# A change to a kernel

A Trainium2 kernel in raw Bass. Each change is traced through the code before it is run; then its result is given, and at the end why.

## The inputs

From the reference program:

~~~python
D_MODEL = 1024
BATCH = 1
SEQ = 128
DEPTH = 2
DEC_BATCH = 1
DEC_SEQ = 512
PAST_LEN = 128
GRID_W = 64
HEAD_DIM = 64
DA_HEADS = 4
DA_WIDTH = DA_HEADS * 2 * HEAD_DIM
NA_HEADS = 8
NA_WIDTH = NA_HEADS * HEAD_DIM
NA_ROWS_MAX = 8
NA_COLS = 16
NA_QUERY_COLS = 16
IN_COLS = 3 * DA_WIDTH + 3 * NA_WIDTH + 2 * D_MODEL
ROPE_BASE = 10000.0
ROPE_PAIRS = HEAD_DIM // 4
QUERY_BLOCK = 128
N_EXPERTS = 16
N_GROUPS = 4
EXPERTS_PER_GROUP = N_EXPERTS // N_GROUPS
TOP_K = 2
D_EXPERT = 256
N_MOD = 6
EPS = 1e-6
kernel_name = "hybrid_diffattn_natten_moe_dit_step"
~~~

The reference program's inputs, by name, type and shape:

~~~text
x_prompt: float32 [1, 128, 1024]
x_sample: float32 [1, 512, 1024]
cache_da_k: float32 [1, 2, 2, 4, 128, 64]
cache_da_v: float32 [1, 2, 4, 128, 128]
cache_na_k: float32 [1, 2, 8, 128, 64]
cache_na_v: float32 [1, 2, 8, 128, 64]
c: float32 [1, 1024]
c_ctx: float32 [1024]
w_mod: float32 [2, 1024, 6144]
b_mod: float32 [2, 6144]
g_norm1: float32 [2, 1024]
g_norm2: float32 [2, 1024]
w_in: float32 [2, 1024, 5120]
g_q_da: float32 [2, 64]
g_k_da: float32 [2, 64]
g_q_na: float32 [2, 64]
g_k_na: float32 [2, 64]
lam_q1: float32 [2, 64]
lam_k1: float32 [2, 64]
lam_q2: float32 [2, 64]
lam_k2: float32 [2, 64]
g_subln: float32 [2, 128]
rpb: float32 [2, 8, 15, 31]
w_br_a: float32 [2, 512, 1024]
w_br_b: float32 [2, 512, 1024]
w_out: float32 [2, 1024, 1024]
w_router: float32 [1024, 16]
b_router: float32 [16]
w_gate: float32 [2, 16, 1024, 256]
w_up: float32 [2, 16, 1024, 256]
w_down: float32 [2, 16, 256, 1024]
~~~

## The kernel

This version passes the check below. Parts that the changes do not touch are left out, as marked.

~~~python
from contextlib import ExitStack
from itertools import count
import numpy as np
import concourse.bass as bass
from concourse import mybir
ALU = mybir.AluOpType
ACT = mybir.ActivationFunctionType
F32, F32R, BF16, F16, I32 = (mybir.dt.float32, mybir.dt.float32r, mybir.dt.bfloat16, mybir.dt.float16,
                              mybir.dt.int32)
AX = mybir.AxisListType
P = 128
D = 1024
DEPTH = 2
NT = 5
KC = D // P
# ... lines 16 to 81 left out
MOD_GROUPS = 3
# ... lines 83 to 96 left out
def program(nc, w_stream, w_moe, x_in, c_cols, params, b_mod2, vecs, g_norm2, da_kc, da_vc, na_kc, na_vc, na_bias,
# ... lines 98 to 100 left out
    with ctx:
        ring_base = (nc.sbuf_base + 63) // 64 * 64
        top = [ring_base]
        def at(name, shape, dt, kb=None):
            size = int(np.prod(shape[1:])) * (2 if dt == BF16 else 4)
            if kb is None:
                off = top[0]
                top[0] += (size + 31) // 32 * 32
            else:
                off = area + int(kb * 1024)
                assert int(kb * 1024) + size <= AREA_KB * 1024, name
            return nc.alloc_sbuf_tensor_at(name, shape, dt, offset=off)
# ... lines 113 to 122 left out
        hT_hi = at("hT_hi", [P, KC, NT * P], F32R)
        hT_lo_off = top[0]
        hT_lo = at("hT_lo", [P, KC, NT * P], F32R)
        def in_lo(name, shape, dt, kb):
            return nc.alloc_sbuf_tensor_at(name, shape, dt, offset=hT_lo_off + int(kb * 1024))
        xT_hi = in_lo("xT_hi", [P, KC, P], F32R, 0)
        xT_lo = in_lo("xT_lo", [P, KC, P], F32R, 4)
        xT = in_lo("xT", [P, KC, P], F32, 0)
# ... lines 131 to 135 left out
        ident = at("ident", [P, P], F32)
# ... lines 137 to 141 left out
        wr = at("wr", [P, KC, N_EXP], F32)
# ... lines 143 to 147 left out
        c_raw = at("c_raw", [P, KC, 2], F32)
        c_act = at("c_act", [P, KC, 32], F32)
        modrow = at("modrow", [P, 512], F32)
# ... lines 151 to 168 left out
        n0 = at("n0", [P, 8], F32)
        nr = at("nr", [P, 8], F32)
# ... lines 171 to 181 left out
        in_tile = at("in_tile", [P, 2, NT], F32)
        tile_at = at("tile_at", [P, 2, NT], F32)
        inv_i = at("inv_i", [P, MOE_TILES], I32)
        slot_f = at("slot_f", [P, 2, NT], F32)
        slot_i = at("slot_i", [P, 2, NT], I32)
        n_tiles = at("n_tiles", [P, N_EXP], F32)
        end_t = at("end_t", [P, N_EXP], F32)
        base_s = at("base_s", [P, N_EXP], F32)
        base1 = at("base1", [P, N_EXP], F32)
        ecmp = at("ecmp", [P, N_OVER, N_EXP], F32)
        etab_f = at("etab_f", [P, N_OVER], F32)
        etab = at("etab", [P, N_OVER], I32)
        area = (top[0] + 63) // 64 * 64
        AREA_KB = 94
        assert area + AREA_KB * 1024 <= nc.sbuf_usable_end, (area, nc.sbuf_usable_end)
        sel = at("sel", [P, NT, N_EXP], F32, 92)
        gsel = at("gsel", [P, NT, N_EXP], F32, 92.3125)
        nb = at("nb", [P, N_EXP, N_EXP], F32, 92.625)
        rc_f = at("rc_f", [P, NRC], F32, 92)
        lam_p = at("lam_p", [P, 2 * HD], F32, 93)
# ... lines 202 to 208 stand in the diff
        sh = at("sh", [P, 2, D], F32, 48)
        gn = at("gn", [P, D], F32, 56)
        hrow = at("hrow", [P, NT, D], F32, 60)
        h2T = [at(f"h2T{i}", [P, KC, P], F32, kb) for i, kb in enumerate((56, 84))]
        qT = at("qT", [P, 4, NT * P], F32, 0)
        kT = at("kT", [P, 4, NKEYS], F32, 10)
        v = at("v", [P, 6, 512], F32, 22)
        v_sh = at("v_sh", [P, 3, 512], F32, 34)
        o_a = at("o_a", [P, NT, 512], F32, 40)
        stg = at("stg", [P, 2, NT, 512], F32, 50)
        sq = at("sq", [P, 2, 512], F32, 70)
        rt1 = at("rt1", [P, 512], F32, 74)
        rt2 = at("rt2", [P, 512], F32, 76)
        e_da = at("e_da", [P, 2, 2, 640], F32, 74)
        a_da = at("a_da", [P, 2, 640], F32, 84)
        pT = at("pT", [P, 2, 5, P], F32, 89)
        oTb_hi = at("oTb_hi", [P, 4, NT * P], F32R, 50)
        oTb_lo = at("oTb_lo", [P, 4, NT * P], F32R, 60)
        bias_na = at("bias_na", [P, 2, 2, WKEYS], F32, 74)
        s_na = at("s_na", [P, 2, WKEYS], F32, 80)
# ... lines 229 to 262 left out
        ps = ctx.enter_context(nc.psum_tensor("ps", [P, 8, 512], F32))
        ps_flat = ps[:].rearrange("p b n -> p (b n)")
        class Signal:
            def __init__(self, name, n, m=0, unit=1, start=0):
                self.sem, self.name, self.n, self.m, self.unit, self.start = sem(name), name, n, m, unit, start
                self.layer = (n + m * MOE_TILES) * unit
            def at(self, l, k, i=None):
                val = l * self.layer + ((k + 1) * self.unit + self.start)
                return val if i is None else val + self.n * self.unit + i * (self.m * self.unit)
        W_USES = [SLOT_USES[s] if s < SLOTS else 0 for s in range(MSLOTS)]
        loaded = [Signal(f"w_loaded{s}", W_USES[s] + BASE_USES, 0, 16) for s in range(MSLOTS)]
        is_hi = Signal("w_hi", len(SPLITS))
        is_lo = Signal("w_lo", len(SPLITS))
        used = [Signal(f"w_used{s}", W_USES[s] + BASE_USES, 0, 1, 1) for s in range(MSLOTS)]
        o_loaded = [Signal(f"o_loaded{s}", N_OVER, 0, 16) for s in range(MU)]
        o_used = Signal("o_used", N_OVER * MU)
        s_const = sem("const_loaded")
        s_x = sem("x_loaded")
        s_zero = sem("zeros_ready")
        s_cact = sem("silu_c")
        s_cond = sem("cond_loaded")
        p_loaded = [sem(f"p_loaded{i}") for i in range(KC // 2)]
        p_used = sem("p_used")
        s_tri = sem("tri_cast")
        s_modini = sem("mod_bias")
        dve_chain = Signal("dve_chain", 0)
        act_chain = Signal("act_chain", ACT_CHAIN)
        m_loaded = [Signal(f"m_loaded{i}", 2 * KC, 0, 16) for i in range(2)]
        m_used = [Signal(f"m_used{i}", 2 * KC, 0, 1, 1) for i in range(2)]
        h_uses = [len(range(b, KC, 3)) for b in range(3)]
        h_loaded = [Signal(f"h_loaded{b}", h_uses[b], 0, 32) for b in range(3)]
        h_used = [Signal(f"h_used{b}", h_uses[b]) for b in range(3)]
# ... lines 295 to 301 stand in the diff
        h_hi = Signal("h_hi", 2 * NT)
        h_lo = Signal("h_lo", 2 * NT)
        root_in = Signal("root_in", 2 * NT)
        root_out = Signal("root_out", 2 * NT)
        y1_scaled = Signal("y1_scaled", NT)
        gate_done = Signal("gate_done", len(GATES) * (NT - 1))
        sg_ready = Signal("sg_ready", N_GATES)
        sg_stored = [Signal(f"sg_stored{b}", N_GATES // 2, 0, 16) for b in range(2)]
        sg_loaded = [Signal(f"sg_loaded{i}", 1, 0, 16) for i in range(len(BRANCHES))]
        modrow_ready = Signal("modrow_ready", MOD_GROUPS)
        mod_stored = Signal("mod_stored", 2 * (MOD_GROUPS - 1), 0, 16)
        par_loaded = Signal("par_loaded", 1, 0, 16)
        nmod_loaded = Signal("norm_mod_loaded", 3, 0, 16)
        shift_loaded = Signal("shift_loaded", 2, 0, 16)
        gate_loaded = Signal("gate_loaded", 4, 0, 16)
        lam_sum = Signal("lam_sum", 1)
        lam_exp = Signal("lam_exp", 1)
        xsq_done = Signal("xsq_done", 3 * NT)
        rs_in = Signal("rs_in", 5)
        rs_out = Signal("rs_out", 5)
        h_ready = Signal("h_ready", NT)
# ... lines 323 to 412 left out
        rows_f = lambda t: Y1[t][:].rearrange("p (a b) -> p a b", b=P)
# ... lines 414 to 420 left out
        def _(sp):
            for s in range(MSLOTS):
                sp.sem_inc(used[s].sem, 1)
            for i in range(2):
                sp.sem_inc(m_used[i].sem, 1)
            for kc in range(KC):
                for i in range(2):
                    sp.dma_start(raw_p[2 * kc + i][:], w_stream[0, NU + 2 * kc + i]).then_inc(p_loaded[kc // 2], 16)
            for i in range(KC // 2):
                sp.wait_ge(p_loaded[i], 64)
            for l in range(DEPTH):
                def mod_pair(g, p):
                    n = (g - 1) * KC + p
                    if l >= 1 and n == 0:
                        sp.wait_ge(h_used[0].sem, h_used[0].at(l - 1, h_uses[0] - 1))
                    for i in range(2):
                        sp.wait_ge(m_used[i].sem, m_used[i].at(l, n - 1))
                        sp.dma_start(raw_m[i][:], w_stream[l, NU + MOD_UNITS * g + 2 * p + i]).then_inc(m_loaded[i].sem, 16)
                def head_pair(p):
                    if l + 1 == DEPTH:
                        return
                    b = p % 3
                    if p == 0:
                        for i in range(2):
                            sp.wait_ge(m_used[i].sem, m_used[i].at(l, 2 * KC - 1))
                    if p == 1:
                        sp.wait_ge(mixed_ready.sem, mixed_ready.at(l, NT - 1))
                    if p == 2:
                        sp.wait_ge(tr_done.sem, tr_done.at(l, TR_NO[("m", NT - 1, 1)]))
                    if p >= 3:
                        sp.wait_ge(h_used[b].sem, h_used[b].at(l, p // 3 - 1))
                    for i in range(2):
                        sp.dma_start(raw_h[b][i][:], w_stream[l + 1, NU + 2 * p + i]).then_inc(h_loaded[b].sem, 16)
                for u in range(NU):
                    s = uslot[u]
                    sp.wait_ge(used[s].sem, used[s].at(l, u // SLOTS - 1))
# ... lines 457 to 467 stand in the diff
                    if u0 + SLOTS < u < u0 + SLOTS + KC:
                        mod_pair(2, u - u0 - SLOTS)
                    if u == FIRST[("w_out", 0)]:
                        head_pair(0)
                    if u == NU - 3:
                        head_pair(1)
                        head_pair(2)
                head_pair(3)
                def weights(n, first, last):
                    for k in range(first, last):
                        w = mslot(n, k)
                        sp.wait_ge(used[w].sem, used[w].at(l, mload(n, k) - 1))
                        sp.dma_start(raw[w][:], w_moe[l, SCHED[n][1], k]).then_inc(loaded[w].sem, 16)
                def over_weights(j):
                    e = sp.value_load(etab[0:1, j:j + 1], min_val=0, max_val=N_EXP - 1)
                    for k in range(MU):
                        if j >= 1:
                            sp.wait_ge(o_used.sem, o_used.at(l, (j - 1) * MU + k))
                        sp.dma_start(over[k][:].rearrange("p (a b) -> p a b", b=512),
                                     w_moe[l, e, k]).then_inc(o_loaded[k].sem, 16)
# ... lines 488 to 496 left out
                for p in range(6, KC):
# ... lines 498 to 514 left out
        def _(po):
# ... lines 516 to 521 left out
            for dst, src in ((ident[:], consts[0]), (tri_f[:], consts[1]),
# ... lines 523 to 529 left out
            for l in range(DEPTH):
                def store_mod(g):
                    po.wait_ge(modrow_ready.sem, modrow_ready.at(l, g))
                    for cond in range(2):
                        po.dma_start(mod_d[l, cond, g * 2048:(g + 1) * 2048].rearrange("(j n) -> j n", n=512),
                                     modrow[cond:P:32, :], accum_op=ALU.add).then_inc(mod_stored.sem, 16)
# ... lines 536 to 549 left out
                po.wait_ge(hx_done.sem, hx_done.at(l, 2 * NT - 1))
# ... lines 551 to 604 left out
                po.wait_ge(mod_stored.sem, mod_stored.at(l, 3))
# ... lines 606 to 642 left out
                for t in range(NT):
                    for j, dst in enumerate((Y1[t], Y2[t])):
# ... lines 645 to 650 left out
            for s in (kv_out, mod_stored, h2_stored, y_stored[0], y_stored[1], sg_stored[0], sg_stored[1]):
# ... lines 652 to 654 left out
        def _(act):
# ... lines 656 to 659 left out
            for l in range(DEPTH):
                def split_hi(s, n):
                    act.wait_ge(loaded[s].sem, loaded[s].at(l, n))
                    act.activation(hi[s][:], raw[s][:], ACT.Copy).then_inc(is_hi.sem, 1)
                def last_scale(t):
                    act.wait_ge(gathered[t].sem, gathered[t].at(l, 1))
                    act.activation(Y1[t][:], Y1[t][:], ACT.Copy, scale=w12[:, 0, t:t + 1]).then_inc(y1_scaled.sem, 1)
                def next_hi(w):
                    act.wait_ge(loaded[w].sem, loaded[w].at(l + 1, 0))
                    act.activation(hi[w][:], raw[w][:], ACT.Copy).then_inc(is_hi.sem, 1)
# ... lines 670 to 675 left out
                def gate(g):
# ... lines 677 to 681 left out
                    act.activation(sg_stage(g), ps[:, 7, :], ACT.Tanh, scale=0.5).then_inc(sg_ready.sem, 1)
                def rs_stage(k):
# ... lines 684 to 687 left out
                    act.activation(rs_0[:], rs_0[:], ACT.Exp, scale=-0.5).then_inc(rs_out.sem, 1)
                def evac(key, dst, scale=1.0):
# ... lines 690 to 693 left out
                    act.activation(dst, src, ACT.Copy, scale=scale).then_inc(tr_act.sem, 1)
# ... lines 695 to 699 left out
                    act.wait_ge(xsq_done.sem, xsq_done.at(l, (1 + c) * NT + t - 1))
                    act.activation(junk[:], x[:, t, c * 512:(c + 1) * 512], ACT.Square,
                                   accum_out=ssum[:, 8 * c + t:8 * c + t + 1]).then_inc(xsq_done.sem, 1)
                def mid_root(t):
                    act.wait_ge(root_in.sem, root_in.at(l, NT + t))
                    act.activation(n0[:, t:t + 1], nv[:, t:t + 1], ACT.Sqrt, scale=1.0 / D).then_inc(root_out.sem, 1)
                def mid_evac(t):
                    if t >= 2:
                        act.wait_ge(rt_done.sem, rt_done.at(l, t - 2))
                    for j in range(2):
                        evac(("h2", t, j), h2T[t % 2][:, 4 * j:4 * j + 4, :])
                def y1_scale(t):
                    act.wait_ge(gathered[t].sem, gathered[t].at(l - 1, 1))
                    act.activation(Y1[t][:], Y1[t][:], ACT.Copy, scale=w12[:, 0, t:t + 1]).then_inc(y1_scaled.sem, 1)
                def head_square(t):
                    if l == 0:
                        act.wait_ge(s_x, 16)
                    else:
                        act.wait_ge(x_ready.sem, x_ready.at(l - 1, t))
                    act.activation(Y2[t][:], x[:, t, :], ACT.Square, accum_out=xss[:, t:t + 1]).then_inc(xsq_done.sem, 1)
# ... lines 720 to 725 stand in the diff
                    for c in range(4):
                        ins = act.activation(f[:, c, :], ps[:, 5, c * P:(c + 1) * P], ACT.Identity,
                                             bias=col_shift(c, GI(t)), scale=col_scale(c, GI(t)))
                    ins.then_inc(hf_act.sem, 1)
                    act.wait_ge(hf_act.sem, hf_act.at(l, t))
                    act.activation(hT_hi[:, 0:4, t * P:(t + 1) * P], f[:, 0:4, :], ACT.Copy).then_inc(h_hi.sem, 1)
                    act.wait_ge(hf_dve.sem, hf_dve.at(l, t))
                    act.activation(hT_hi[:, 4:KC, t * P:(t + 1) * P], f[:, 4:KC, :], ACT.Copy).then_inc(h_hi.sem, 1)
                def qk_evac(first, b, t):
                    act.wait_ge(*sums(l, ("w_in", first + b), t))
                    e = (first // 3 * 2 + b) * NT + t
                    if e >= 2:
                        act.wait_ge(sum_ready.sem, sum_ready.at(l, e - 2))
                    if first == 3 and b == 0 and t == 0:
                        act.wait_ge(oss_done.sem, oss_done.at(l, NT - 1))
                        for i in range(2):
                            act.wait_ge(sg_stored[i].sem, sg_stored[i].at(l, N_GATES // 4 - 1))
                    if first == 3 and b == 1 and t == 0:
                        act.wait_ge(kv_out.sem, kv_out.at(l, 1))
                    act.activation(sq[:, t % 2, :], ps[:, t, :], ACT.Square)
                    act.activation(stg[:, b, t, :], ps[:, t, :], ACT.Copy).then_inc(pj_act.sem, 1)
                if l == 0:
                    for t in range(NT):
# ... lines 749 to 754 stand in the diff
                    head_evac(0)
                    unit_hi(2)
                    unit_hi(3)
                    for t in range(1, NT):
                        head_evac(t)
                        if t == 1:
                            unit_hi(4)
                            unit_hi(5)
                        qk_evac(0, 0, t - 1)
# ... lines 764 to 772 stand in the diff
                        head_evac(t)
                        if t + 1 < NT:
                            head_square(t + 1)
# ... lines 776 to 794 stand in the diff
                                    qk_evac(first, b, t)
                                continue
                            col = PROMPT if t == 0 else (t - 1) * P
# ... lines 798 to 803 stand in the diff
                                act.wait_ge(lam_sum.sem, lam_sum.at(l, 0))
                                act.activation(lam_e[:], lam_s[:], ACT.Exp).then_inc(lam_exp.sem, 1)
                        if b == 1:
                            if first == 0 and l >= 1:
                                act.wait_ge(x_spilled.sem, x_spilled.at(l - 1, 0))
                            for t in range(NT):
                                if t == 2:
                                    rs_stage(rs_k + 1)
                                evac((names[0], t), qT[:, :, t * P:(t + 1) * P])
                qkv(0, ("q", "k"), 0)
                def da_exp(i, m):
                    nk = P if DA_UNITS[i][0] == 0 else 640
                    act.wait_ge(mx_done.sem, mx_done.at(l, 2 * i + m))
                    if i >= 2:
                        act.wait_ge(cb_done.sem, cb_done.at(l, i - 2))
                    act.activation(e_da[:, i % 2, m, 0:nk], ps_flat[:, m * 1024:m * 1024 + nk],
                                   ACT.Exp, bias=neg_m[:, 2 * (i % 2) + m:2 * (i % 2) + m + 1],
                                   accum_out=z[:, 2 * (i % 2) + m:2 * (i % 2) + m + 1]).then_inc(ex_done.sem, 1)
                for i in range(len(DA_UNITS) + 2):
                    if i < len(DA_UNITS):
                        da_exp(i, 0)
# ... lines 825 to 834 left out
                    if i >= 2 and DA_UNITS[i - 2][1] == DA_HEADS - 1:
# ... lines 836 to 840 left out
                        act.activation(o_a[:, t, :], ps[:, 4, :], ACT.Copy).then_inc(oc_done.sem, 1)
# ... lines 842 to 856 left out
                for j in range(len(NA_UNITS) // 2 + 1):
# ... lines 858 to 862 left out
                    if j >= 1 and NA_UNITS[2 * j - 1][1] == NA_HEADS - 1:
                        t = NA_UNITS[2 * j - 1][0]
                        act.wait_ge(nav_done.sem, nav_done.at(l, t))
                        act.activation(oTb_hi[:, :, t * P:(t + 1) * P],
                                       ps[:, 4, :].rearrange("p (a b) -> p a b", b=P), ACT.Copy).then_inc(nob_hi.sem, 1)
# ... lines 868 to 897 left out
                act.activation(score[:].rearrange("p a b -> p (a b)"), ps[:, 0, 0:NT * N_EXP], ACT.Tanh,
                               scale=0.5).then_inc(tanh_done.sem, 1)
# ... lines 900 to 902 left out
                def x_in_act(n):
                    for j in range(2):
                        act.wait_ge(xt_done.sem, xt_done.at(l, 2 * n + j))
                        dst = xT_hi if IS_BASE[n] else xT
                        act.activation(dst[:, 4 * j:4 * j + 4, :],
                                       ps[:, 5 + j, :].rearrange("p (a b) -> p a b", b=P), ACT.Copy).then_inc(xt_act.sem, 1)
                def ys(n):
# ... lines 910 to 912 left out
                    act.activation(ysb[n % 2][:, 0:512], ps[:, 2, :], ACT.Copy).then_inc(y_act.sem, 1)
                x_in_act(0)
                for n in range(MOE_TILES):
# ... lines 916 to 928 left out
                    act.activation((hidT_hi if IS_BASE[n] else hidT)[:],
                                   ps[:, 7, 0:2 * P].rearrange("p (a b) -> p a b", b=P), ACT.Copy).then_inc(ht_act.sem, 1)
# ... lines 931 to 944 left out
        def _(dve):
# ... lines 946 to 954 left out
            for l in range(DEPTH):
                def step():
                    return next(steps)
                def chained(ins):
                    ins.then_inc(dve_chain.sem, 1)
                    return step()
                def after(n):
                    dve.wait_ge(dve_chain.sem, dve_chain.at(0, n))
# ... lines 963 to 974 left out
                def rs_stage(k, src, n, scale):
                    dve.tensor_scalar(rs_v[:, 0:n], src, scale, EPS, ALU.mult, ALU.add).then_inc(rs_in.sem, 1)
# ... lines 977 to 986 left out
                def lo_evac(key, dst_hi, dst_lo, scale=None):
# ... lines 988 to 990 left out
                    if scale is None:
                        dve.tensor_tensor(dst_lo, src, dst_hi.bitcast(F32), ALU.subtract).then_inc(tr_dve.sem, 1)
                    else:
                        dve.scalar_tensor_tensor(out=dst_lo, in0=src, scalar=scale, in1=dst_hi.bitcast(F32),
# ... lines 995 to 1004 left out
                def mid_modulate(t):
                    if t == 0:
                        dve.wait_ge(shift_loaded.sem, shift_loaded.at(l, 1))
                    after(chained(dve.scalar_tensor_tensor(out=hrow[:, t, :], in0=x[:, t, :], scalar=nr[:, t:t + 1],
                                                           in1=G[:, GI(t), :], op0=ALU.mult, op1=ALU.mult)))
                    dve.tensor_tensor(hrow[:, t, :], hrow[:, t, :], sh[:, GI(t), :], ALU.add).then_inc(h_ready.sem, 1)
                def head_rows(l):
                    if l >= 1:
                        dve.wait_ge(mod_stored.sem, mod_stored.at(l - 1, 3))
                        dve.wait_ge(h_used[(KC - 1) % 3].sem, h_used[(KC - 1) % 3].at(l - 1, (KC - 1) // 3))
                    else:
                        dve.wait_ge(p_used, KC)
                    dve.tensor_copy(modrow[:], ps[:, 7, :]).then_inc(modrow_ready.sem, 1)
                def head_vectors(l):
                    dve.wait_ge(vec_loaded.sem, vec_loaded.at(l, 0))
                    dve.wait_ge(mt_done.sem, mt_done.at(l, 0))
                    cols = ps[:, 1, :].rearrange("p (j g r) -> p j g r", g=4, r=32)[:, :, :, 0:2]
                    after(chained(dve.tensor_tensor(mT[:], cols, vec[:, 0:32].rearrange("p (j g r) -> p j g r", g=4, r=2),
                                                    ALU.add)))
                    dve.scalar_tensor_tensor(out=mT[:, :, 2:4, :], in0=mT[:, :, 2:4, :], scalar=1.0,
                                             in1=vec[:, 32:48].rearrange("p (j g r) -> p j g r", g=2, r=2),
                                             op0=ALU.add, op1=ALU.mult).then_inc(mt_ready.sem, 1)
                def mean_square(t):
                    dve.wait_ge(xsq_done.sem, xsq_done.at(l, t))
                    dve.tensor_scalar(nv[:, t:t + 1], xss[:, t:t + 1], 1.0 / D, EPS, ALU.mult, ALU.add).then_inc(root_in.sem, 1)
                def inverse_root(k, t):
                    c = slice(t, t + 1)
                    dve.wait_ge(root_out.sem, root_out.at(l, k * NT + t))
                    after(chained(dve.reciprocal(n0[:, c], n0[:, c])))
                    after(chained(dve.scalar_tensor_tensor(out=nr[:, c], in0=n0[:, c], scalar=n0[:, c], in1=nv[:, c],
# ... lines 1035 to 1045 stand in the diff
                        dve.wait_ge(mt_ready.sem, mt_ready.at(l, 0))
                    dve.wait_ge(hx_done.sem, hx_done.at(l, 2 * t + 1))
                    for c in range(4, KC):
                        ins = dve.tensor_scalar(f[:, c, :], ps[:, 6, (c - 4) * P:(c - 3) * P], col_scale(c, GI(t)),
                                                col_shift(c, GI(t)), ALU.mult, ALU.add)
                    ins.then_inc(hf_dve.sem, 1)
                def head_lo(t):
                    f = rows_f(t)
                    for j in range(2):
                        cs = slice(4 * j, 4 * j + 4), slice(t * P, (t + 1) * P)
                        dve.wait_ge(h_hi.sem, h_hi.at(l, 2 * t + j))
                        dve.tensor_tensor(hT_lo[:, cs[0], cs[1]], f[:, cs[0], :], hT_hi[:, cs[0], cs[1]].bitcast(F32),
                                          ALU.subtract).then_inc(h_lo.sem, 1)
                def head_sum(first, b, t):
                    dve.wait_ge(pj_act.sem, pj_act.at(l, (first + b) * NT + t))
                    dve.tensor_reduce(ssum[:, 8 * t:8 * t + 8],
                                      sq[:, t % 2, :].rearrange("p (h d) -> p h d", d=HD),
                                      AX.X, ALU.add).then_inc(sum_ready.sem, 1)
                def mix_rows(l, t):
                    dve.wait_ge(y1_scaled.sem, y1_scaled.at(l, t))
                    return chained(dve.scalar_tensor_tensor(out=Y1[t][:], in0=Y2[t][:], scalar=w12[:, 1, t:t + 1],
                                                            in1=Y1[t][:], op0=ALU.mult, op1=ALU.add))
                def gate_rows(l, t, n):
                    if t == 0:
                        dve.wait_ge(gate_loaded.sem, gate_loaded.at(l, 3))
                    after(n)
                    return chained(dve.tensor_tensor(Y1[t][:], Y1[t][:], gt[:, GI(t), :], ALU.mult))
                def add_rows(t, n):
                    after(n)
                    dve.tensor_tensor(x[:, t, :], x[:, t, :], Y1[t][:], ALU.add).then_inc(x_ready.sem, 1)
                if l == 0:
                    for t in range(NT):
# ... lines 1078 to 1085 stand in the diff
                    head_half(0)
                    unit_lo(1)
# ... lines 1088 to 1094 stand in the diff
                        if t == 1:
                            unit_lo(4)
                            unit_lo(5)
                        if t >= 2:
                            head_sum(0, 0, t - 2)
                else:
                    add_rows(0, gate_rows(l - 1, 0, mix_rows(l - 1, 0)))
                    for t in range(NT):
                        mean_square(t)
# ... lines 1104 to 1110 stand in the diff
                        head_lo(t)
                head_sum(0, 0, NT - 2)
                dve.wait_ge(par_loaded.sem, par_loaded.at(l, 0))
                for j in range(2):
                    q0, k0 = PAR["lam_q1"][0] + 64 * j, PAR["lam_k1"][0] + 64 * j
                    ins = dve.tensor_tensor_reduce(
                        out=lam_p[:, 64 * j:64 * j + 64], in0=par[:, q0:q0 + 64], in1=par[:, k0:k0 + 64], scale=1.0,
                        scalar=0.0, op0=ALU.mult, op1=ALU.add, accum_out=lam_s[:, j:j + 1])
                ins.then_inc(lam_sum.sem, 1)
                for n in ("gq_da", "gq_na"):
                    a, b = PAR[n]
                    after(chained(dve.tensor_scalar(par[:, a:b], par[:, a:b], HD ** -0.5, None, ALU.mult)))
                a, b = PAR["g_subln"]
                c0 = PAR["one_less"][0]
                after(chained(dve.tensor_scalar(gsub_s[:], par[:, a:b], par[:, c0:c0 + 1], None, ALU.mult)))
                head_sum(0, 0, NT - 1)
                def lam_stage():
                    dve.wait_ge(lam_exp.sem, lam_exp.at(l, 0))
                    c0 = PAR["lam_init"][0]
                    after(chained(dve.tensor_tensor(neg_lam[:], lam_e[:, 1:2], lam_e[:, 0:1], ALU.subtract)))
# ... lines 1131 to 1153 left out
                def qkv(first, names, rs_k, rotate):
                    for b in range(2):
                        u0 = FIRST[("w_in", first + b)]
# ... lines 1157 to 1159 left out
                        if u0 > 0:
                            for t in range(NT):
                                head_sum(first, b, t)
                        dve.wait_ge(sum_ready.sem, sum_ready.at(l, (first // 3 * 2 + b) * NT + NT - 1))
# ... lines 1164 to 1216 left out
                def na_max(i):
# ... lines 1218 to 1228 left out
                    dve.tensor_tensor_reduce(out=s_na[:, i % 2, :], in0=ps[:, i % 4, 0:WKEYS],
                                             in1=bias_na[:, j % 2, h % 2, :], scale=1.0, scalar=-3.0e38,
# ... lines 1231 to 1415 left out
                    if n >= 1:
                        ys(n - 1)
                    if n == 1 and l + 1 < DEPTH:
                        head_vectors(l + 1)
                    if IS_BASE[n]:
                        dve.wait_ge(ht_act.sem, ht_act.at(l, n))
                        dve.tensor_tensor(hidT_lo[:], ps[:, 7, 0:2 * P].rearrange("p (a b) -> p a b", b=P),
                                          hidT_hi[:].bitcast(F32), ALU.subtract).then_inc(ht_lo.sem, 1)
                    if n >= 1 and IS_BASE[n]:
                        moe_lo(n, 5)
                    if nxt is None and l + 1 < DEPTH:
                        for w in range(3):
                            next_lo(w)
                ys(MOE_TILES - 1)
                if l + 1 < DEPTH:
                    for w in range(3, SLOTS):
                        next_lo(w)
                else:
                    for t in range(NT):
                        add_rows(t, gate_rows(l, t, mix_rows(l, t)))
# ... lines 1436 to 1450 stand in the diff
                if kc % 2 == 0:
                    pe.wait_ge(p_loaded[kc // 2], 64)
                for i in range(2):
                    for j in range(2):
                        row = 64 * i + 32 * j
                        ins = pe.matmul(ps[row:row + 32, 7, :], c_act[:, kc, :], raw_p[2 * kc + i][:, j, :],
                                        start=(kc == 0), stop=(kc == KC - 1))
                ins.then_inc(p_used, 1)
                if kc == 5:
                    head_rows_in(0, 0)
            def head_columns(l):
                pe.wait_ge(modrow_ready.sem, modrow_ready.at(l, 0))
                for j in range(4):
                    ins = pe.transpose(ps[:, 1, j * P:(j + 1) * P], modrow[:, j * P:(j + 1) * P], ident[:])
                ins.then_inc(mt_done.sem, 1)
            head_columns(0)
            pe.wait_ge(s_tri, 1)
            for l in range(DEPTH):
                def mod_pair(g, kc):
                    if kc == 0 and g == 1:
                        pe.wait_ge(modrow_ready.sem, modrow_ready.at(l, 0))
                    if kc == 0 and g == 2:
                        pe.wait_ge(sg_ready.sem, sg_ready.at(l, N_GATES // 2 - 1))
                    n = (g - 1) * KC + kc
                    for i in range(2):
                        pe.wait_ge(m_loaded[i].sem, m_loaded[i].at(l, n))
                    for i in range(2):
                        for j in range(2):
                            row = 64 * i + 32 * j
                            ins = pe.matmul(ps[row:row + 32, 7, :], c_act[:, kc, :], raw_m[i][:, j, :],
                                            start=(kc == 0), stop=(kc == KC - 1))
                        ins.then_inc(m_used[i].sem, 1)
                def head_pair(p):
# ... lines 1484 to 1489 left out
                    for i in range(2):
                        for j in range(2):
                            row = 64 * i + 32 * j
                            ins = pe.matmul(ps[row:row + 32, 7, :], c_act[:, p, :], raw_h[b][i][:, j, :],
                                            start=(p == 0), stop=(p == KC - 1))
                    ins.then_inc(h_used[b].sem, 1)
                def transposes(key, srcs):
# ... lines 1497 to 1503 left out
                    for j, src in enumerate(srcs):
                        ins = pe.transpose(ps[:, 5 + n % 2, j * P:(j + 1) * P], src, ident[:])
# ... lines 1506 to 1508 left out
                def pass3(out, w_hi, w_lo, m_hi, m_lo, first, last):
                    pe.matmul(out, w_hi, m_hi, start=first, stop=False)
# ... lines 1511 to 1562 left out
                def gate_half(n):
                    g = n // 2
                    kind, t = GATES[g // NT], g % NT
                    if n % N_GATES == 0:
                        pe.wait_ge(modrow_ready.sem, modrow_ready.at(l, n // N_GATES + 1))
                    elif n % 2 == 0:
                        pe.wait_ge(sg_ready.sem, sg_ready.at(l, g - 1))
                    for k in (2 * (n % 2), 2 * (n % 2) + 1):
                        u = FIRST[kind] + k
                        s = uslot[u]
                        if t == 0:
                            pe.wait_ge(is_lo.sem, is_lo.at(l, SPLIT_NO["u", u]))
                        ins = unit_tile(ps[:, 7, :], u, k, KQ["w_in"], t, hT_hi, hT_lo)
                        if t == NT - 1:
                            ins.then_inc(used[s].sem, 1)
                        elif k == KQ["w_in"] - 1:
                            ins.then_inc(gate_done.sem, 1)
                def head_unit(k, t):
                    if k == 0:
                        pe.wait_ge(h_lo.sem, h_lo.at(l, 2 * t + 1))
                    if k == (1 if l == 0 else KQ["w_in"] - 1) and t + 1 < NT:
                        head_rows_in(l, t + 1)
                def qkv(first, names):
                    e = first // 3 * 2
# ... lines 1587 to 1600 stand in the diff
                        project(("w_in", first), hT_hi, hT_lo, after_unit=mods(0))
                    project(("w_in", first + 1), hT_hi, hT_lo, after_unit=mods(1))
                    def qk_transposes(k, t):
                        if k not in (0, 3):
                            return
                        b = k // 3
                        pe.wait_ge(qk_ready.sem, qk_ready.at(l, (e + b) * NT + t))
                        transposes((names[b], t), blocks(stg[:, b, t, :]))
                    project(("w_in", first + 2), hT_hi, hT_lo, before_tile=qk_transposes, after_unit=mods(2))
                    pe.wait_ge(tr_act.sem, tr_act.at(l, TR_NO[(names[1], NT - 1)]))
                    pe.wait_ge(pj_act.sem, pj_act.at(l, (first + 2) * NT + NT - 1))
                qkv(0, ("q", "k"))
                def da_scores(i):
                    t, h = DA_UNITS[i]
                    if (t, h) == (1, 0):
                        pe.wait_ge(ctx_k.sem, ctx_k.at(l, 0))
                        pe.wait_ge(ctx_v.sem, ctx_v.at(l, 0))
                    cs = slice(t * P, (t + 1) * P)
                    keys = slice(PROMPT, PROMPT + P) if t == 0 else slice(0, 512)
                    for m in range(2):
# ... lines 1621 to 1732 left out
                def router(t):
# ... lines 1734 to 1736 left out
                    for k in range(KC):
                        ins = pe.matmul(ps[:, 0, t * N_EXP:(t + 1) * N_EXP], h2T[t % 2][:, k, :], wr[:, k, :],
                                        start=(k == 0), stop=(k == KC - 1))
# ... lines 1740 to 1772 left out
                for p in range(5, KC):
                    head_pair(p)
                def x_transposes(n):
                    pe.wait_ge(xg_loaded[n % 2].sem, xg_loaded[n % 2].at(l, n // 2))
                    for j in range(2):
                        for q in range(4):
                            c = 4 * j + q
                            ins = pe.transpose(ps[:, 5 + j, q * P:(q + 1) * P], xg[n % 2][:, c * P:(c + 1) * P], ident[:])
                        ins.then_inc(xt_done.sem, 1)
                def gate_up(n):
# ... lines 1783 to 1788 left out
                    for k in range(4):
                        if IS_BASE[n]:
                            w = mslot(n, k)
                            pe.wait_ge(is_lo.sem, is_lo.at(l, msplit(n, k)))
                            for j in range(2):
                                kc = 2 * k + j
                                ins = pass3(ps[:, 0, :], xT_hi[:, kc, :], xT_lo[:, kc, :], hi[w][:, j, :], lo[w][:, j, :],
                                            kc == 0, kc == KC - 1)
                            ins.then_inc(used[w].sem, 1)
                        else:
                            pe.wait_ge(o_loaded[k].sem, o_loaded[k].at(l, SCHED[n][1]))
                            for j in range(2):
                                kc = 2 * k + j
                                ins = pe.matmul(ps[:, 0, :], xT[:, kc, :], over[k][:, j * 512:(j + 1) * 512],
                                                start=(kc == 0), stop=(kc == KC - 1))
# ... lines 1804 to 1826 left out
                def hid_transposes(n):
                    pe.wait_ge(hid_done.sem, hid_done.at(l, n))
                    for j in range(2):
                        ins = pe.transpose(ps[:, 7, j * P:(j + 1) * P], hid[:, j * P:(j + 1) * P], ident[:])
# ... lines 1831 to 1856 left out
def layouts(a):
# ... lines 1858 to 1879 left out
    c_cols = np.stack([a["c_ctx"], a["c"][0]]).reshape(2, KC, P).transpose(2, 1, 0)
# ... lines 1881 to 1898 left out
    wrt = a["w_router"].reshape(KC, P, N_EXP).transpose(1, 0, 2)
# ... lines 1900 to 1936 left out
~~~

## The check

Each version is built for the chip and then run in the instruction-level simulator with its race detector on. The run must end, and the outputs must be finite and agree with the reference within bounds. A version can fail by a data race, a semaphore race, a deadlock, NaN or inf, wrong values, a read of memory that it has not written, or a refusal by the build. The simulator fills memory that was never written with NaN and refuses most reads of bytes that still belong to an earlier tile.

## Change 1, to the kernel above

~~~diff
--- before.py
+++ after.py
@@ -202,7 +202,6 @@
         tri_f = at("tri_f", [P, P], F32, 48)
         x = at("x", [P, NT, D], F32, 0)
         gt = at("gt", [P, 2, D], F32, 20)
-        diag = [at(f"diag{i}", [P, P], F32, 48 + 0.5 * i) for i in range(4)]
         Y1 = [at(f"y1_{t}", [P, D], F32, kb) for t, kb in enumerate((36, 74, 78, 82, 86))]
         Y2 = [at(f"y2_{t}", [P, D], F32, 50 + 4 * t) for t in range(NT)]
         G = at("G", [P, 2, D], F32, 40)
@@ -295,7 +294,8 @@
         vec_loaded = Signal("vec_loaded", 1, 0, 16)
         mt_done = Signal("mt_done", 1)
         mt_ready = Signal("mt_ready", 1)
-        diag_ready = Signal("diag_ready", NT)
+        nr_ready = Signal("nr_ready", NT)
+        xn_ready = Signal("xn_ready", NT)
         hx_done = Signal("hx_done", 2 * NT)
         hf_act = Signal("hf_act", NT)
         hf_dve = Signal("hf_dve", NT)
@@ -457,11 +457,13 @@
                     sp.dma_start(raw[s][:], w_stream[l, u]).then_inc(loaded[s].sem, 16)
                     if u == 3:
                         mod_pair(1, 0)
-                    if u == 5:
-                        for p in range(1, 5 if l == 0 else 3):
+                    if u == 5 and l == 0:
+                        for p in range(1, 5):
                             mod_pair(1, p)
-                    if 9 <= u <= (11 if l == 0 else 13):
-                        mod_pair(1, u - (4 if l == 0 else 6))
+                    if l == 0 and 9 <= u <= 11:
+                        mod_pair(1, u - 4)
+                    if l >= 1 and 9 <= u <= 15:
+                        mod_pair(1, u - 8)
                     u0 = FIRST[("w_in", 3)]
                     if u == u0 + 3:
                         mod_pair(2, 0)
@@ -720,6 +722,9 @@
                 def head_root(t):
                     act.wait_ge(root_in.sem, root_in.at(l, t))
                     act.activation(n0[:, t:t + 1], nv[:, t:t + 1], ACT.Sqrt).then_inc(root_out.sem, 1)
+                def head_xn(t):
+                    act.wait_ge(nr_ready.sem, nr_ready.at(l, t))
+                    act.activation(Y1[t][:], x[:, t, :], ACT.Copy, scale=nr[:, t:t + 1]).then_inc(xn_ready.sem, 1)
                 def head_evac(t):
                     f = rows_f(t)
                     act.wait_ge(hx_done.sem, hx_done.at(l, 2 * t))
@@ -749,6 +754,8 @@
                         head_square(t)
                     for t in range(NT):
                         head_root(t)
+                    for t in range(NT):
+                        head_xn(t)
                     unit_hi(0)
                     unit_hi(1)
                     act.wait_ge(mt_ready.sem, mt_ready.at(l, 0))
@@ -764,9 +771,10 @@
                 else:
                     act.wait_ge(mt_ready.sem, mt_ready.at(l, 0))
                     y1_scale(0)
-                    y1_scale(1)
                     head_square(0)
                     head_root(0)
+                    y1_scale(1)
+                    head_xn(0)
                     for t in range(NT):
                         if t + 2 < NT:
                             y1_scale(t + 2)
@@ -776,19 +784,22 @@
                             head_root(t + 1)
                         if t >= 1:
                             qk_evac(0, 0, t - 1)
+                        if t + 1 < NT:
+                            head_xn(t + 1)
                 qk_evac(0, 0, NT - 1)
                 unit_hi(SLOTS)
+                def mod_rows(g):
+                    act.wait_ge(m_used[1].sem, m_used[1].at(l, g * KC - 1))
+                    act.wait_ge(mod_stored.sem, mod_stored.at(l, 2 * g - 3))
+                    act.activation(modrow[:], ps[:, 7, :], ACT.Copy).then_inc(modrow_ready.sem, 1)
                 def qkv(first, names, rs_k):
                     for b in range(3):
                         u0 = FIRST[("w_in", first + b)]
                         if u0 > 0:
                             for u in range(u0, u0 + 4):
                                 ahead(u)
-                        if b == 2:
-                            g = first // 3 + 1
-                            act.wait_ge(m_used[1].sem, m_used[1].at(l, g * KC - 1))
-                            act.wait_ge(mod_stored.sem, mod_stored.at(l, 2 * g - 3))
-                            act.activation(modrow[:], ps[:, 7, :], ACT.Copy).then_inc(modrow_ready.sem, 1)
+                        if b == 2 and (first > 0 or l == 0):
+                            mod_rows(first // 3 + 1)
                         for t in range(NT):
                             if b < 2:
                                 if u0 > 0:
@@ -798,6 +809,8 @@
                             evac((names[1], t), kT[:, :, col:col + P])
                             act.wait_ge(*sums(l, ("w_in", first + b), t))
                             act.activation(v[:, 5 if t == 0 else t - 1, :], ps[:, t, :], ACT.Copy).then_inc(pj_act.sem, 1)
+                        if b == 2 and first == 0 and l >= 1:
+                            mod_rows(1)
                         if b == 0:
                             rs_stage(rs_k)
                             if first == 0:
@@ -1035,11 +1048,10 @@
                                                            op0=ALU.mult, op1=ALU.mult)))
                     after(chained(dve.tensor_scalar(nr[:, c], nr[:, c], -0.5 if k == 0 else -0.5 / D, 1.5,
                                                     ALU.mult, ALU.add)))
-                    after(chained(dve.tensor_tensor(nr[:, c], nr[:, c], n0[:, c], ALU.mult)))
-                def head_diag(t):
-                    if t >= 4:
-                        dve.wait_ge(hx_done.sem, hx_done.at(l, 2 * (t - 4) + 1))
-                    dve.tensor_scalar(diag[t % 4][:], ident[:], nr[:, t:t + 1], None, ALU.mult).then_inc(diag_ready.sem, 1)
+                    if k == 0:
+                        dve.tensor_tensor(nr[:, c], nr[:, c], n0[:, c], ALU.mult).then_inc(nr_ready.sem, 1)
+                    else:
+                        after(chained(dve.tensor_tensor(nr[:, c], nr[:, c], n0[:, c], ALU.mult)))
                 def head_half(t):
                     f = rows_f(t)
                     if t == 0:
@@ -1078,8 +1090,6 @@
                         mean_square(t)
                     for t in range(NT):
                         inverse_root(0, t)
-                        if t < 4:
-                            head_diag(t)
                     head_rows(0)
                     head_vectors(0)
                     unit_lo(0)
@@ -1088,7 +1098,6 @@
                     head_lo(0)
                     unit_lo(2)
                     unit_lo(3)
-                    head_diag(4)
                     for t in range(1, NT):
                         head_half(t)
                         head_lo(t)
@@ -1104,7 +1113,6 @@
                         if t >= 2:
                             head_sum(0, 0, t - 2)
                         inverse_root(0, t)
-                        head_diag(t)
                         if t + 1 < NT:
                             add_rows(t + 1, gate_rows(l - 1, t + 1, mix_rows(l - 1, t + 1)))
                         head_half(t)
@@ -1436,15 +1444,14 @@
         @blk.tensor
         def _(pe):
             def head_rows_in(l, t):
-                pe.wait_ge(diag_ready.sem, diag_ready.at(l, t))
+                pe.wait_ge(xn_ready.sem, xn_ready.at(l, t))
                 if t >= 1:
                     pe.wait_ge(hf_act.sem, hf_act.at(l, t - 1))
                     pe.wait_ge(hf_dve.sem, hf_dve.at(l, t - 1))
                 for j in range(2):
                     for q in range(4):
                         c = 4 * j + q
-                        ins = pe.matmul(ps[:, 5 + j, q * P:(q + 1) * P], x[:, t, c * P:(c + 1) * P], diag[t % 4][:],
-                                        start=True, stop=True)
+                        ins = pe.transpose(ps[:, 5 + j, q * P:(q + 1) * P], Y1[t][:, c * P:(c + 1) * P], ident[:])
                     ins.then_inc(hx_done.sem, 1)
             pe.wait_ge(s_cact, 1)
             for kc in range(KC):
@@ -1587,14 +1594,12 @@
                     g = first // 3 + 1
                     def mods(b):
                         def after_unit(k):
-                            n = 4 * b + k + (-1 if first else 1 if l == 0 else -2)
+                            n = 4 * b + k + (-1 if first else 1 if l == 0 else -4)
                             if 0 <= n < KC:
                                 mod_pair(g, n)
                         return after_unit
                     if first == 0:
                         if l >= 1:
-                            mod_pair(1, 0)
-                            mod_pair(1, 1)
                             head_rows_in(l, 0)
                         project_by_tile(("w_in", 0), hT_hi, hT_lo, lambda t: mod_pair(1, t) if l == 0 else None, head_unit)
                     else:
~~~

### Trace

1. The hunks in order.
- `diag` (area 48 to 50 KB) goes.
- `diag_ready` becomes `nr_ready` and `xn_ready`, NT=5 counts each.
- SP issues `mod_pair(1, ·)` for l>=1 at u=3 (n=0) and u=9..15 (n=1..7).
- ACT gains `head_xn`, which writes `Y1[t]` from `x` and `nr`.
- At l=0 five `head_xn` calls precede `unit_hi(0)`; at l=1 they are threaded through the tile loop.
- `mod_rows(1)` moves after the b=2 tiles for l>=1.
- DVE loses `head_diag`; `inverse_root(0, t)` now ends with an `nr_ready` increment.
- PE `head_rows_in` transposes `Y1[t]` with `ident` into banks 5 and 6.
- PE `mods` uses offset -4 for l>=1, and two early `mod_pair` calls go.

2. Is the aliasing of `Y1[t]` and `f` safe? `rows_f(t)` is `Y1[t]` viewed as eight 128-column blocks. The j=0 transposes read columns 0..511 and raise `hx_done` to 2t+1; `head_evac` waits `hx_done.at(l, 2 * t)` and writes `f[:, c, :]` for c=0..3, the same columns. `head_half` waits `2 * t + 1` and writes c=4..7. Each half is overwritten only after its own transposes completed, so the line pair closes this.

3. Are the sources of `head_xn` ordered? It waits `nr_ready.at(l, t)`. `nr_ready` follows `mean_square`, which waits `xsq_done`, whose square waited `s_x` or `x_ready.at(l - 1, t)`. At l=1 `add_rows` reads `Y1[t]` before `x_ready`, so the overwrite of `Y1[t]` comes after that read. The increment sits on the instruction that writes `nr`. The next writer of `nr`, `inverse_root(1, t)`, follows DVE waits on `hx_done`, hence follows `xn_ready`.

4. Removing `head_diag` takes away one wait, on `hx_done` of tile t-4, which protected only `diag[t % 4]`. Dropping the final `after(chained(...))` for k=0 leaves no DVE reader of `nr` in the head. The chain counter uses one iterator, so fewer steps stay consistent.

5. Does PE read `ident` too early? The first read is now at kc==5 of layer 0, before `head_columns(0)`. PE waits `xn_ready(0)`, raised by ACT after `nr_ready(0)` from DVE. The earlier version read `ident` on DVE in `head_diag` immediately after `inverse_root`, with no constant wait there, so DVE's order against the constant load lies before it, in the omitted start-up lines. ACT and PE inherit it. The transpose is fp32 in and out, into banks 5 and 6; the Trainium skill's PSUM page allows it, and the open accumulation is in bank 7, a different zero region.

6. Layer 0 progress. ACT does five squares and five roots, then `head_xn(0..4)`. DVE does five `mean_square`, then five `inverse_root`, each needing only `root_out`. PE at kc=5 needs `xn_ready(0)`, which needs nothing from kc 6 or 7. DVE `head_rows` waits `p_used` KC=8 after all `nr_ready`. No cycle.

7. New earliness at layer 0: previously `Y1` was first written after `mt_ready`, hence after `p_used` 8; now `head_xn` writes areas 36 to 40 and 74 to 90 KB while `raw_p` may still be loading or being read. Does `raw_p` (16 units) lie there? Its allocation is in omitted lines, so an overlap is neither shown nor excluded. The printed buffers that sit at those offsets, such as `rt1`, `e_da` and `v_sh`, belong to later phases.

8. Layer 1 tile loop, t=0. ACT: `y1_scale(0)`, square, root, `y1_scale(1)`, `head_xn(0)`. DVE iteration 0 gives `nr_ready(0)`, PE transposes, `head_evac(0)` runs. `add_rows(1)` needs `y1_scaled(1)`, already issued. Middle, t=2: `head_xn(3)` stands behind `qk_evac(0, 0, 1)`. That needs tile 1's sums; PE is then in tile 2, stopping before `head_rows_in(1, 3)` at its k=3 hook, so tile 1 is complete. Its `sum_ready` for e-2 is negative. DVE iteration 3 runs `head_sum(0, 0, 1)`, needing that same `qk_evac`, before `inverse_root(0, 3)`; ACT issues `qk_evac` ahead of `head_xn(3)`. Last, t=3: `qk_evac(2)` needs `head_sum` 0, done in DVE iteration 2, then `head_xn(4)`. All edges point backwards.

9. Modulation units, l=1. The hidden unit counts are read as 4 units a group and, since `unit_hi(0..5)` precede `unit_hi(SLOTS)`, SLOTS=6. PE consumes n=0..3 after units 4..7 and n=4..7 after units 8..11. SP issues n=1 after loading u=9, which waits for unit 3's slot, and waits `m_used` of n=0, raised after unit 4; units up to 9 are loaded by then. n=4 follows u=12 (slot of unit 6) and is needed after unit 8. n=7 follows u=15 (slot of unit 9), waits n=6 after unit 10, and is needed after unit 11. Group 2 starts at the earliest at u=15, behind n=7 in the source. No cycle, and the orders match: 0..7 on both engines.

10. Does moving `mod_rows(1)` stall anything? It waits `m_used[1].at(l, 7)`, met after unit 11, and `mod_stored.at(l, -1)`, the previous layer's total. ACT's b=2 tiles wait for transposes and sums, which PE produces without `modrow_ready(l, 1)`; PE ends `qkv(0)` on `tr_act` and `pj_act`. The first `gate_half` wants `modrow_ready` index 1, and bank 7 holds the sum until then. GpSimd's `store_mod(1)` is later than before; its neighbours are omitted, but `ctx_k` is first awaited by PE in `da_scores(1, 0)`, while ACT reaches `mod_rows(1)` without any DA result. `modrow`'s prior reader, `head_columns`, finished before `mt_ready`, which ACT awaited.

11. Later reuse of `x`: kT and qT are written by ACT after `head_evac` has waited `hx_done` of every tile, which PE raises only after waiting `xn_ready`; GpSimd waits `hx_done.at(l, 2 * NT - 1)`, which follows all `xn_ready`.

12. No printed line yields a fault. The riskiest access is the early layer-0 write of `Y1[t]`; its alias with `f` is closed by the `hx_done` waits, while its relation to `raw_p` rests on omitted offsets. The forecast is a pass, with a race there as the main residual risk.

Verdict before the run: it passes the check (chance of passing: 73 in 100).

### Result

The version passed the check. It also gave the right result on a Trainium2 chip.

## Why change 1 passed

A near version deadlocked:

~~~text
DeadlockException: Deadlock detected!
simulate(): machine quiescent with 37 timeline(s) still parked — deadlock:
  core 0 I-1232: parked on SemWait { wait: SyncWait { sync_type: semaphore, id: 119, ant_name: Some("w_used5"), wait_mode: sem_ge_imm, wait_value: Some(20), wait_reg: None }, receive_overhead_ns: 0 }
  core 0 I-14252: parked on SemWait { wait: SyncWait { sync_type: semaphore, id: 193, ant_name: Some("tr_act"), wait_mode: sem_ge_imm, wait_value: Some(127), wait_reg: None }, receive_overhead_ns: 29 }
[cut]
~~~

From that version to this one:

~~~diff
--- before.py
+++ after.py
@@ -789,4 +789,8 @@
                 qk_evac(0, 0, NT - 1)
                 unit_hi(SLOTS)
+                def mod_rows(g):
+                    act.wait_ge(m_used[1].sem, m_used[1].at(l, g * KC - 1))
+                    act.wait_ge(mod_stored.sem, mod_stored.at(l, 2 * g - 3))
+                    act.activation(modrow[:], ps[:, 7, :], ACT.Copy).then_inc(modrow_ready.sem, 1)
                 def qkv(first, names, rs_k):
                     for b in range(3):
@@ -795,9 +799,6 @@
                             for u in range(u0, u0 + 4):
                                 ahead(u)
-                        if b == 2:
-                            g = first // 3 + 1
-                            act.wait_ge(m_used[1].sem, m_used[1].at(l, g * KC - 1))
-                            act.wait_ge(mod_stored.sem, mod_stored.at(l, 2 * g - 3))
-                            act.activation(modrow[:], ps[:, 7, :], ACT.Copy).then_inc(modrow_ready.sem, 1)
+                        if b == 2 and (first > 0 or l == 0):
+                            mod_rows(first // 3 + 1)
                         for t in range(NT):
                             if b < 2:
@@ -809,4 +810,6 @@
                             act.wait_ge(*sums(l, ("w_in", first + b), t))
                             act.activation(v[:, 5 if t == 0 else t - 1, :], ps[:, t, :], ACT.Copy).then_inc(pj_act.sem, 1)
+                        if b == 2 and first == 0 and l >= 1:
+                            mod_rows(1)
                         if b == 0:
                             rs_stage(rs_k)
~~~

The place most easily broken is group 1's copy out of bank 7 in layer 1. PE issues `mod_pair(g, n)` at `n = 4 * b + k - 4`, so n=7 comes after unit b=2, k=3. In that same unit `qk_transposes` transposes the k rows into banks 5 and 6. ACT evacuates them in its b=2 tile loop with `evac((names[1], t), ...)`.

The near version kept the `m_used[1]` wait for n=7 ahead of that loop. ACT then waited for a pair that PE issues only after five k transposes, while PE needed `tr_act` from evacuations queued behind ACT's wait. The message fits: one instruction is parked on `tr_act` at 127, likely PE's; the one on `w_used5` is likely SP, waiting for a slot PE cannot release. The `transposes` wait itself is left out.

Here `if b == 2 and first == 0 and l >= 1: mod_rows(1)` stands after the tile loop, so the evacuations come first. The early position stays safe elsewhere: in layer 0, n=7 falls at b=1, k=2; in group 2 at b=2, k=0, before the k=3 transposes. The kernel before the change used -2, which put n=7 at b=2, k=1. The deciding rule comes from the code: a queue's wait must not precede the work that lets its setter proceed.

The trace in hindsight. Step 10 decided it: the moved wait is met after unit 11, and the b=2 tiles need nothing from `modrow_ready`. It did not spell out why the old position would deadlock, namely the k=3 transposes needing `tr_act`. Step 9's order of modulation pairs stands; its SLOTS=6 and unit numbering were inferred. Step 7's doubt about `raw_p` rested on left-out offsets; the clean run reports no such race. Step 5 relied on left-out start-up lines, and step 11 on left-out GpSimd neighbours. The passing run gives no deadlock in step 8's threaded loop.

To carry over. When interleaved work is shifted later in another engine's unit loop, recompute the unit that raises its last signal, and check that the waiting engine has first issued every evacuation that unit needs.
